# A change to a kernel

A Trainium2 kernel in raw Bass. Each change is traced through the code before it is run; then its result is given, and at the end why.

## The inputs

From the reference program:

~~~python
D_MODEL = 1024
BATCH = 1
SEQ = 512
DEPTH = 2
MEM_LEN = 256
EPS = 1e-6
ROPE_THETA = 500000.0
Q_BLOCK = 128
DIFF_HEADS = 8
DIFF_HEAD_DIM = 64
DIFF_V_DIM = 2 * DIFF_HEAD_DIM
DIFF_ROT_DIM = DIFF_HEAD_DIM // 4
DIFF_QK_WIDTH = DIFF_HEADS * 2 * DIFF_HEAD_DIM
DIFF_V_WIDTH = DIFF_HEADS * DIFF_V_DIM
DIFF_LAMBDA_STD = 0.1
MLA_HEADS = 8
MLA_Q_LORA = 512
MLA_KV_LORA = 256
MLA_NOPE_DIM = 64
MLA_ROPE_DIM = 32
MLA_V_DIM = 64
MLA_QK_DIM = MLA_NOPE_DIM + MLA_ROPE_DIM
MLA_V_WIDTH = MLA_HEADS * MLA_V_DIM
CROSS_HEADS = 4
CROSS_HEAD_DIM = 128
CROSS_WIDTH = CROSS_HEADS * CROSS_HEAD_DIM
N_BRANCHES = 3
FFN_HIDDEN = -(-8 * D_MODEL // (3 * 256)) * 256
IN_SIZES = (DIFF_QK_WIDTH, DIFF_QK_WIDTH, DIFF_V_WIDTH, MLA_Q_LORA, MLA_KV_LORA, MLA_ROPE_DIM, CROSS_WIDTH, N_BRANCHES * D_MODEL)
IN_COLS = sum(IN_SIZES)
IN_SPLIT_POINTS = tuple(sum(IN_SIZES[:j + 1]) for j in range(len(IN_SIZES) - 1))
kernel_name = "hybrid_diffattn_mla_memxattn_gated_trunk"
def setup_inputs(seed: int = 0) -> dict:
    key = jax.random.key(seed)
    ks = iter(jax.random.split(key, 32))
    def w(shape):
        return jax.random.normal(next(ks), shape, jnp.float32) * (shape[-2] ** -0.5)
    def gain(shape):
        return 1.0 + 0.02 * jax.random.normal(next(ks), shape, jnp.float32)
    x = jax.random.normal(next(ks), (BATCH, SEQ, D_MODEL), jnp.float32)
    mem = jax.random.normal(next(ks), (BATCH, MEM_LEN, D_MODEL), jnp.float32)
    offsets = jax.random.randint(next(ks), (BATCH, 1), 0, 1024, dtype=jnp.int32)
    positions = offsets + jnp.arange(SEQ, dtype=jnp.int32)[None, :]
    return {
        "x": x,
        "mem": mem,
        "positions": positions,
        "attn_norm_w": gain((DEPTH, D_MODEL)),
        "w_in": w((DEPTH, D_MODEL, IN_COLS)),
        "diff_lambda": DIFF_LAMBDA_STD * jax.random.normal(next(ks), (DEPTH, 4, DIFF_HEAD_DIM), jnp.float32),
        "diff_subln_w": gain((DEPTH, DIFF_V_DIM)),
        "w_o_diff": w((DEPTH, DIFF_V_WIDTH, D_MODEL)),
        "mla_q_norm_w": gain((DEPTH, MLA_Q_LORA)),
        "mla_w_uq": w((DEPTH, MLA_Q_LORA, MLA_HEADS * MLA_QK_DIM)),
        "mla_kv_norm_w": gain((DEPTH, MLA_KV_LORA)),
        "mla_w_ukv": w((DEPTH, MLA_KV_LORA, MLA_HEADS * (MLA_NOPE_DIM + MLA_V_DIM))),
        "w_o_mla": w((DEPTH, MLA_V_WIDTH, D_MODEL)),
        "mem_norm_w": gain((DEPTH, D_MODEL)),
        "w_mem_kv": w((DEPTH, D_MODEL, 2 * CROSS_WIDTH)),
        "w_o_cross": w((DEPTH, CROSS_WIDTH, D_MODEL)),
        "w_out": w((DEPTH, D_MODEL, D_MODEL)),
        "ffn_norm_w": gain((DEPTH, D_MODEL)),
        "w_gate_up": w((DEPTH, D_MODEL, 2 * FFN_HIDDEN)),
        "w_down": w((DEPTH, FFN_HIDDEN, D_MODEL)),
        "final_norm_w": gain((D_MODEL,)),
    }
def setup_inputs(seed=0):
    import zlib
    import numpy as np
    out = dict(_drawn_inputs(seed))
    spreads = {}
    factors = {'attn_norm_w': 2.793,
     'diff_subln_w': 4.478,
     'mla_q_norm_w': 8.0,
     'mla_kv_norm_w': 8.0,
     'mem_norm_w': 8.0,
     'ffn_norm_w': 2.901,
     'final_norm_w': 2.949}
    for name, (base, spread) in spreads.items():
        noise = np.random.default_rng([zlib.crc32(name.encode()), seed]).standard_normal(out[name].shape)
        drawn = base * np.exp(spread * noise) if base else spread * noise
        out[name] = __import__('jax').numpy.asarray(drawn.astype(out[name].dtype))
    for name, factor in factors.items():
        out[name] = (out[name] * factor).astype(out[name].dtype)
    return out
~~~

## The kernel

This version passes the check below. Parts that the changes do not touch are left out, as marked.

~~~python
import math
from contextlib import ExitStack
import numpy as np
import concourse.bass as bass
from concourse import mybir
F32 = mybir.dt.float32
F32R = mybir.dt.float32r
BF16 = mybir.dt.bfloat16
I32 = mybir.dt.int32
ACT = mybir.ActivationFunctionType
ALU = mybir.AluOpType
AX = mybir.AxisListType
P = 128
D = 1024
SEQ = 512
MEM = 256
# ... lines 17 to 19 left out
KD = D // P
NT = SEQ // P
NM = MEM // P
HEADS = 8
CROSS = 4
ROT_D, ROT_M = 16, 32
Q_LORA, KV_LORA = 512, 256
QT, KVT = Q_LORA // P, KV_LORA // P
# ... lines 28 to 33 stand in the diff
C_DQ, C_DK, C_DV, C_CQ, C_CKV, C_KR, C_XQ, C_GATE = 0, 1024, 2048, 3072, 3584, 3840, 3872, 4384
MASKED = -3.0e38
# ... lines 36 to 39 left out
GATES_N, GATES_A, GATES_Z, GATES_B, GATES_L = 0, 1, 4, 5, 19
NOPE, ROPE_M, V_M = 64, 32, 64
CAUSAL = NT * (NT + 1) // 2 * P
G_ATTN, G_FFN, G_MEM, G_Q, G_KV, G_SUB, G_LAM, G_N = 0, 8, 16, 24, 28, 30, 31, 32
# ... lines 44 to 47 left out
class Tally:
    def __init__(self, sem, by, before=1, **stages):
        self.sem, self.by, self.start, total = sem, by, {}, 0
        for name, (per, steps) in stages.items():
            self.start[name] = (total, per)
            total += per * steps
        self.total, self.before = total, before
    def at(self, layer, stage, step=0, k=0):
        base, per = self.start[stage]
        return layer * self.total + step * per + (self.before + base + k)
    def index(self, layer, stage, step=0, k=0):
        base, per = self.start[stage]
        return layer * self.total + step * per + (base + k)
    def end(self, layers):
# ... lines 62 to 68 stand in the diff
            return ctx.enter_context(nc.semaphore(name))
        def bank(name):
            return ctx.enter_context(nc.psum_tensor(name, [P, 512], F32))
        cursor = [(nc.sbuf_base + 2047) // 2048 * 2048]
        def here(name, shape, dt=F32):
            t = nc.alloc_sbuf_tensor_at(name, shape, dt, offset=cursor[0])
            size = int(np.prod(shape[1:])) * (2 if dt == BF16 else 4)
            cursor[0] += (size + 31) // 32 * 32
            return t
# ... lines 78 to 86 left out
        h_hi = here("h_hi", [P, KD, SEQ], F32R)
        h_lo = here("h_lo", [P, KD, SEQ], F32R)
        raw = [here(f"raw{s}", [P, KD * P]) for s in range(2)]
        w_hi = [here(f"w_hi{s}", [P, KD * P], F32R) for s in range(4)]
        w_lo = [here(f"w_lo{s}", [P, KD * P], F32R) for s in range(4)]
        tables_d = here("tables_d", [P, 2, SEQ])
        cos_d, sin_d = tables_d[:, 0, :], tables_d[:, 1, :]
        cos_m, sin_m = (here(n, [P, SEQ]) for n in ("cos_m", "sin_m"))
        x_sum_at = cursor[0]
        x_sum = here("x_sum", [P, SEQ])
        rstd_x = nc.alloc_sbuf_tensor_at("rstd_x", [P, SEQ], F32, offset=x_sum_at)
# ... lines 98 to 104 left out
        ident = here("ident", [P, P])
        ident_b = here("ident_b", [P, P], BF16)
        mask_b = here("mask_b", [P, 2, P], BF16)
        ones = here("ones", [P, P])
        ones_r = here("ones_r", [P, P], F32R)
        gains = here("gains", [P, P])
        gl = here("gl", [P, G_N])
# ... lines 112 to 117 stand in the diff
        assert cursor[0] <= nc.sbuf_usable_end, (cursor[0], nc.sbuf_usable_end)
        def at(name, offset, shape, dt=F32):
            return nc.alloc_sbuf_tensor_at(name, shape, dt, offset=base + offset)
        KB = 1024
        outs = at("outs", 0, [P, 16, SEQ])
        outs_lo = at("outs_lo", 0, [P, 16, SEQ], F32R)
# ... lines 124 to 131 stand in the diff
        cq_hi = at("cq_hi", 32 * KB, [P, QT, SEQ], F32R)
        cq_lo = at("cq_lo", 40 * KB, [P, QT, SEQ], F32R)
        ckv_hi = at("ckv_hi", 48 * KB, [P, KVT, SEQ], F32R)
        ckv_lo = at("ckv_lo", 52 * KB, [P, KVT, SEQ], F32R)
        T = 56 * KB
# ... lines 137 to 146 left out
        mkT = at("mkT", T + 34 * KB, [P, SEQ])
# ... lines 148 to 187 left out
        y_out = nc.alloc_sbuf_tensor_at("y_out", [P, NT, D], F32, offset=h_at)
        proj = [bank("proj0"), bank("proj1")]
        score = [bank("score0"), bank("score1"), bank("score2")]
        flip = [bank("flip0"), bank("flip1")]
        att = bank("att")
# ... lines 193 to 198 stand in the diff
        assert sum(per * steps for per, steps in SLOTS.values()) % 4 == 0
        slot_lo = Tally(sem("slot_lo"), "pool", 2, **SLOTS)
        slot_done = Tally(sem("slot_done"), "pe", **SLOTS)
# ... lines 202 to 212 left out
        exp_done = Tally(sem("exp_done"), "act", C=(4, CROSS), B=(12, HEADS))
        prob_ready = Tally(sem("prob_ready"), "ve", C=(1, CROSS), B=(2, HEADS))
        FLIPS = dict(C=(4, CROSS), B=(7, HEADS))
        flip_full = Tally(sem("flip_full"), "pe", **FLIPS)
        flip_hi = Tally(sem("flip_hi"), "act", **FLIPS)
        flip_read = Tally(sem("flip_read"), "ve", **FLIPS)
        ATT = dict(C=(1, CROSS), B=(2, HEADS))
        att_full = Tally(sem("att_full"), "pe", **ATT)
        att_read = Tally(sem("att_read"), "ve", **ATT)
        kv_copied = Tally(sem("kv_copied"), "act", C=(2, CROSS))
        xq_copied = Tally(sem("xq_copied"), "ve", C=(1, CROSS))
        v_copied = Tally(sem("v_copied"), "ve", B=(1, HEADS))
        GATE = dict(N=(1, 1), A=(3, 1), Z=(1, 1), B=(2, HEADS - 1), L=(5, 1))
        gate_copied = Tally(sem("gate_copied"), "act", **GATE)
        gate_stored = [Tally(sem(f"gate_stored{b}"), "act", A=((32, 16)[b], 1), Z=((0, 16)[b], 1), B=(16, HEADS - 1), L=((48, 32)[b], 1)) for b in range(2)]
# ... lines 228 to 240 stand in the diff
        SQ = dict(C=(1, CROSS), F=(4, 2), H=(2, 4))
# ... lines 242 to 253 stand in the diff
        mem_loaded = Tally(sem("mem_loaded"), "act", H=(32, 1))
        memh_hi = Tally(sem("memh_hi"), "act", N1=(KD, 1))
        memh_lo = Tally(sem("memh_lo"), "ve", N1=(KD, 1))
# ... lines 257 to 277 left out
        pre_vec, mem_stored, tables_stored, mem_scaled, rope_ready = (sem(n) for n in ("pre_vec", "mem_stored", "tables_stored", "mem_scaled", "rope_ready"))
        x_moved, x_squared, mem_copied = (sem(n) for n in ("x_moved", "x_squared", "mem_copied"))
# ... lines 280 to 293 stand in the diff
        ]
        def ring(stage, s, e=0):
            first, per = slot_done.start[stage]
            return (first + e * per + s) % 4
        def of_head(n, k):
            return ("Z", 0, (8, 0, 7)[k]) if n == 0 else ("B", n - 1, (0, 1, 3)[k])
        V, Q, K = range(3)
# ... lines 301 to 317 left out
        def _(sp):
# ... lines 319 to 322 left out
            def slot(l, stage, step, s, *parts):
                sp.wait_ge(slot_lo.sem, slot_lo.at(l, stage, step, s - 1))
                assert len(parts) == 2
                half = ring(stage, s, step if stage == "B" else 0) % 2
                for col, src in parts:
                    n, width = src.shape[1], src.shape[2]
                    sp.dma_start(raw[half][:, col:col + n * width].rearrange("p (k n) -> p k n", k=n),
                                 src).then_inc(raw_full[half], 16)
            def tiles(w, l, k0, k1, col, width=P):
                v = w.rearrange("l (k p) n -> l p k n", p=P)
                v = v[l:l + 1] if isinstance(l, int) else v[bass.ds(l, 1)]
                v = v[:, :, k0:k1, bass.ds(col, width)]
                return v.rearrange("a p k n -> (a p) k n")
            def whole(w, l, col):
                return (0, tiles(w, l, 0, 4, col)), (4 * P, tiles(w, l, 4, 8, col))
# ... lines 338 to 346 left out
            def gate(l, i):
                return whole(w_in, l, C_GATE + i * P)
            for l in range(DEPTH):
# ... lines 350 to 355 left out
                slot(l, "N", 0, 1, *gate(l, GATES_N))
                if l == 0:
                    sp.dma_start(mem_in[:, :, :], mem[0, :, :].rearrange("(t p) d -> p t d", p=P)).then_inc(in_mem, 16)
                slot(l, "N", 0, 2, *whole(w_in, l, C_CQ))
                slot(l, "N", 0, 3, *whole(w_mem_kv, l, 0))
# ... lines 361 to 372 stand in the diff
                slot(l, "Z", 0, 3, *two_tiles(l, 2 * P))
                slot(l, "Z", 0, 4, *gate(l, GATES_Z))
                slot(l, "Z", 0, 5, *wide(l, 0))
                slot(l, "Z", 0, 6, *wide(l, HEADS * NOPE))
                slot(l, "Z", 0, 7, *whole(w_in, l, C_DK))
# ... lines 378 to 402 left out
                            slot(l, "H", jj, 4 * e + c, (0, tiles(w_down, l, k, k + 3, jj * (2 * P) + e * P)),
                                 (3 * P, tiles(w_down, l, k + 3, k + n, jj * (2 * P) + e * P)))
# ... lines 405 to 410 left out
        def _(pool):
# ... lines 412 to 444 left out
            def low(s):
                for c in range(0, KD * P, 2 * P):
                    cols = slice(c, c + 2 * P)
                    ins = g.tensor_tensor(w_lo[s][:, cols], raw[s % 2][:, cols], w_hi[s][:, cols].bitcast(F32), ALU.subtract)
# ... lines 449 to 454 left out
        def _(pe):
# ... lines 456 to 483 left out
            def sum_squares(l, stage, k, *tiles):
                pe.wait_ge(ssq_read.sem, ssq_read.at(l, stage, 0, k))
                for n, t in enumerate(tiles):
                    ins = mm(ssq[:, :], ones[:, :], t, start=n == 0, stop=n == len(tiles) - 1)
                ins.then_inc(ssq_full.sem, 1)
            def flip_bank(l, stage, step, k):
                pe.wait_ge(flip_read.sem, flip_read.at(l, stage, step, k - 1) if stage == "B" or k else flip_read.at(l, stage, step, 0))
                return flip_of(step, k) if stage == "B" else flip[k % 2]
            def causal_scores(l, h, n):
                pe.wait_ge(exp_done.sem, exp_done.at(l, "B", h, 4 * n))
# ... lines 494 to 509 left out
                    pe.wait_ge(prob_ready.sem, prob_ready.at(l, "B", h, n + 1))
# ... lines 511 to 520 left out
                pe.wait_ge(flip_read.sem, flip_read.at(l, "B", h, 7))
                pe.wait_ge(att_read.sem, att_read.at(l, "B", h, 1))
# ... lines 523 to 525 left out
                pe.wait_ge(flip_read.sem, flip_read.at(l, "B", h, 4))
                pe.wait_ge(att_read.sem, att_read.at(l, "B", h))
# ... lines 528 to 533 left out
                pe.wait_ge(v_copied.sem, v_copied.at(l, "B", h, 1))
# ... lines 535 to 540 left out
            def query_tiles(l, s, banks, frees):
                for n in range(2):
                    unit(l, "Z", 0, s, banks[n], frees[n], QT, cq_rhs, first=n * QT * P).then_inc((tile_done, slot_done)[n].sem, 1)
            def key_tiles(l, s, banks):
                w = ring("Z", s)
                pe.wait_ge(slot_lo.sem, slot_lo.at(l, "Z", 0, s + 1))
                pe.wait_ge(pair_lo.sem, pair_lo.at(l, "A", 0, QT + KVT))
                for n, b in enumerate(banks):
                    pe.wait_ge(uq_copied.sem, uq_copied.at(l, "Z", 0, n + 1))
# ... lines 550 to 555 stand in the diff
                for t, b in enumerate(banks):
                    pe.wait_ge(k_nope_copied.sem, k_nope_copied.at(l, "Z", 0, t + 1))
                    c = slice(t * P, (t + 1) * P)
                    product([(b[:, :], ckv_hi[:, k, c], ckv_lo[:, k, c], w_hi[w][:, 512 * k:512 * k + 512], w_lo[w][:, 512 * k:512 * k + 512])
                             for k in range(KVT)]).then_inc((tile_done if t < 3 else slot_done).sem, 1)
            def head_squares(l, h):
                pe.wait_ge(a_split.sem, a_split.at(l, "B", h, 1))
# ... lines 563 to 565 left out
                pe.wait_ge(mla_ready.sem, mla_ready.at(l, "B", h, 1))
                pe.wait_ge(mq_copied.sem, mq_copied.at(l, "B", h, 1))
                causal_scores(l, h, 0)
            def head(l, h):
# ... lines 570 to 572 left out
                unit(l, "B", h, 0, 0, (gate_copied, gate_copied.at(l, "B", h)) if h else (diff_ready, diff_ready.at(l, "B", 0, 2)),
                     KD, h_rhs, w=w(0)).then_inc(slot_done.sem, 1)
                if h:
                    pe.wait_ge(diff_ready.sem, diff_ready.at(l, "B", h, 2))
                    head_squares(l, h - 1)
                pe.wait_ge(qk_split.sem, qk_split.at(l, "B", h, 2))
                causal_scores(l, h, 1)
                causal_flip(l, h, 0, 0)
                unit(l, "B", h, 1, 1, (ssq_read, ssq_read.at(l, "B", h)) if h else (v_copied, v_copied.at(l, "B", 0, 1)),
                     KD, h_rhs, w=w(1)).then_inc(slot_done.sem, 1)
                causal_flip(l, h, 0, 1)
                causal_scores(l, h, 2)
                unit(l, "B", h, 2, 0, (v_copied, v_copied.at(l, "B", n, 1)), KD, h_rhs, w=w(2)).then_inc(slot_done.sem, 1)
                latent_attend(l, h)
                unit(l, "B", h, 3, 1, (diff_ready, diff_ready.at(l, "B", n, 1)), KD, h_rhs, w=w(3)).then_inc(slot_done.sem, 1)
# ... lines 588 to 590 left out
                unit(l, "B", h, 4, 0, None, 4, lambda k: h_rhs(k + 4), first=4 * P, start=False, w=w(4)).then_inc(slot_done.sem, 1)
# ... lines 592 to 595 left out
                def gate(i, b, free):
                    unit(l, "L", 0, i, b, free, KD, h_rhs).then_inc(slot_done.sem, 1)
                gate(0, 0, (gate_copied, gate_copied.at(l, "L")))
                pe.wait_ge(diff_ready.sem, diff_ready.at(l, "B", h, 2))
                head_squares(l, h - 1)
                pe.wait_ge(qk_split.sem, qk_split.at(l, "B", h, 2))
# ... lines 602 to 612 left out
                unit(l, "L", 0, 4, 0, None, 4, lambda k: h_rhs(k + 4), first=4 * P, start=False).then_inc(slot_done.sem, 1)
                causal_attend(l, h)
                pe.wait_ge(a_squared.sem, a_squared.at(l, "L", 0, 1))
                pe.wait_ge(gate_copied.sem, gate_copied.at(l, "L", 0, 4))
                pe.wait_ge(exp_done.sem, exp_done.at(l, "B", h + 1))
# ... lines 618 to 635 left out
                pe.wait_ge(kv_copied.sem, kv_copied.at(l, "C", i, 2))
                pe.wait_ge(xq_copied.sem, xq_copied.at(l, "C", i, 1))
                pe.wait_ge(exp_done.sem, exp_done.at(l, "C", i))
# ... lines 639 to 643 left out
                pe.wait_ge(prob_ready.sem, prob_ready.at(l, "C", i, 1))
# ... lines 645 to 650 left out
                pe.wait_ge(flip_read.sem, flip_read.at(l, "C", i, 4))
                pe.wait_ge(att_read.sem, att_read.at(l, "C", i))
# ... lines 653 to 655 left out
                pe.wait_ge(kv_copied.sem, kv_copied.at(l, "C", i, 2))
# ... lines 657 to 660 left out
                unit(l, "C", i, 0, 0, (kv_copied, kv_copied.at(l, "C", i + 1)), KD, h_rhs).then_inc(slot_done.sem, 1)
# ... lines 662 to 664 left out
                unit(l, "C", i, 3, 1, (kv_copied, kv_copied.at(l, "C", i + 1, 1)), KD, h_rhs).then_inc(slot_done.sem, 1)
# ... lines 666 to 684 left out
                     before=lambda k: pe.wait_ge(pair_lo.sem, pair_lo.at(l, "A", 0, k + 1 - KD))).then_inc(slot_done.sem, 1)
# ... lines 686 to 689 left out
                    pe.wait_ge(sq_added.sem, sq_added.at(l, "C"))
                    sum_squares(l, "N1", 0, x_sum[:, :])
                unit(l, "N", 0, 1, score[1], (oc_used, oc_used.at(l, "E")), KD, h_rhs).then_inc(slot_done.sem, 1)
# ... lines 693 to 700 left out
                unit(l, "N", 0, 2, 1, (tile_ready, tile_ready.at(l, "C")), KD, h_rhs).then_inc(slot_done.sem, 1)
                if l == 0:
                    pe.wait_ge(sq_added.sem, sq_added.at(l, "C"))
                    sum_squares(l, "N1", 0, x_sum[:, :])
                    pe.wait_ge(mem_copied, KD // 2)
                pe.wait_ge(memh_lo.sem, memh_lo.at(l, "N1", 0, KD))
                project_mem(l, "N", 0, 3, att, (att_read, att_read.at(l, "C")))
                project_mem(l, "N", 0, 4, score[0], (exp_done, exp_done.at(l, "C")))
                pe.wait_ge(gate_copied.sem, gate_copied.at(l, "N", 0, 1))
                flip_memory(l, 0)
            for l in range(DEPTH):
# ... lines 712 to 715 left out
                    project_mem(l, "C", i, 1, 1, (tile_ready, tile_ready.at(l, "C", i + 1)))
# ... lines 717 to 723 left out
                unit(l, "A", 0, 0, 0, (kv_copied, kv_copied.at(l, "C", CROSS)), KD, h_rhs).then_inc(slot_done.sem, 1)
                if l == 0:
                    pe.wait_ge(rope_ready, 1)
                    pe.wait_ge(flip_read.sem, flip_read.at(l, "C", i, 2))
                    flip_rope((0, 1))
                unit(l, "A", 0, 1, 1, (tile_ready, tile_ready.at(l, "C", CROSS)), KD, h_rhs).then_inc(slot_done.sem, 1)
                if l == 0:
                    flip_rope((2, 3))
                pe.wait_ge(sq_added.sem, sq_added.at(l, "F"))
                sum_squares(l, "A", 0, q_sum[:, :])
# ... lines 734 to 758 stand in the diff
                    head(l, h)
                last_head(l, HEADS - 1)
# ... lines 761 to 779 left out
                                pe.wait_ge(ssq_read.sem, ssq_read.at(l, "B", HEADS))
                                pe.wait_ge(gate_copied.sem, gate_copied.at(l, "L", 0, 5))
                            if e == 0:
                                pe.wait_ge(mix_split.sem, mix_split.at(l, "E", 0, k + 1))
                        unit(l, "F", jj, e, e % 2, (tile_ready, tile_ready.at(l, "F", jj, e - 1)), KD,
                             lambda k: (mix_hi[:, k, :], mix_lo[:, k, :]), before=mixed).then_inc(slot_done.sem, 1)
                unit(l, "G", 0, 0, 0, (tile_ready, tile_ready.at(l, "F", 1, 3)), KD, h_rhs,
                     before=lambda k: pe.wait_ge(pair_lo.sem, pair_lo.at(l, "F", 0, k + 1))).then_inc(slot_done.sem, 1)
                pe.wait_ge(sq_added.sem, sq_added.at(l, "H"))
# ... lines 789 to 802 left out
                    unit(l, "H", jj, 4 * e + c, e, (tile_ready, tile_ready.at(l, "H", jj, e - 1)) if c == 0 else None, n,
                         lambda q: (hid_hi[:, k + q, :], hid_lo[:, k + q, :]), start=c == 0, stop=c == 3).then_inc(slot_done.sem, 1)
# ... lines 805 to 829 left out
        def _(act):
# ... lines 831 to 841 left out
            def split_ahead(l, stage, step, s, e=0):
                n = slot_hi.index(l, stage, step, s)
                act.wait_ge(slot_done.sem, slot_done.at(l, stage, step, s))
                q = s + AHEAD
                w = ring(stage, q, e)
                act.wait_ge(raw_full[w % 2], n * 16 + (AHEAD * 16 + (16 if w % 2 else 32)))
                copy(w_hi[w][:, :], raw[w % 2][:, :]).then_inc(slot_hi.sem, 1)
            def copy_gate(l, stage, step, s, b, k):
                t = gate_stored[k % 2]
                act.wait_ge(slot_done.sem, slot_done.at(l, stage, step, s + 1))
                act.wait_ge(t.sem, t.at(l, stage, step, 16 * (k // 2)))
                copy(gate_out[k % 2][:, :], proj[b][:, :]).then_inc(gate_copied.sem, 1)
            def store_gate(l, stage, step, k, i, first=0):
                act.wait_ge(gate_copied.sem, gate_copied.at(l, stage, step, k - first + 1))
                act.dma_start(gate_scratch[bass.ds(i, 1), :, :].rearrange("a p n -> (a p) n"), gate_out[k % 2][:, :]).then_inc(gate_stored[k % 2].sem, 16)
# ... lines 857 to 877 left out
                    act.wait_ge(att_full.sem, att_full.at(l, "B", h, n))
# ... lines 879 to 883 left out
                act.wait_ge(att_full.sem, att_full.at(l, "B", h))
# ... lines 885 to 887 left out
                    act.wait_ge(tile_done.sem, tile_done.at(l, "Z", 0, s))
                else:
                    act.wait_ge(slot_done.sem, slot_done.at(l, "Z", 0, s + 1))
# ... lines 891 to 893 left out
                    act.wait_ge(tile_done.sem, tile_done.at(l, "Z", 0, k + 4))
# ... lines 895 to 911 left out
            def rms(l, stage, step, k, sums=ssq, r=rstd):
                act.wait_ge(ssq_full.sem, ssq_full.at(l, stage, step, k + 1))
                sc.activation(r[:, :], sums[:, :], ACT.Ln, bias=eps[:, 0:1]).then_inc(ssq_read.sem, 1)
                act.wait_ge(ssq_read.sem, ssq_read.at(l, stage, step, k + 1))
                sc.activation(r[:, :], r[:, :], ACT.Exp, scale=-0.5).then_inc(rms_ready.sem, 1)
            def pair_high(l, stage, k, dst, step=0):
                act.wait_ge(pair_ready.sem, pair_ready.at(l, stage, step, k + 1))
                copy(dst, pair[:, k % 2, :]).then_inc(pair_hi.sem, 1)
# ... lines 920 to 1061 left out
            def new_layer(l):
# ... lines 1063 to 1080 left out
                act.dma_start(gate_scratch[GATES_N, :, :], gate_n_raw[:, :]).then_inc(gate_n_stored.sem, 16)
                if l == 0:
                    for f, b in enumerate(mem_bank):
                        act.wait_ge(memh_lo.sem, memh_lo.at(l, "N1", 0, 2 * f + 2))
                        copy(mem_n[:, 2 * f:2 * f + 2, :].rearrange("p k n -> p (k n)"), b[:, :]).then_inc(mem_copied, 1)
                    act.wait_ge(mem_copied, KD // 2)
                    act.dma_start(mem_scratch[:, :, :], mem_n[:, :, :]).then_inc(mem_stored, 16)
# ... lines 1088 to 1093 stand in the diff
                out_cross(l, "N", 0, 4, score[0], vT[:, 0:MEM], MEM)
                split_ahead(l, "N", 0, 4)
                memory_high(l, 0)
            for l in range(DEPTH):
# ... lines 1098 to 1109 left out
                i = CROSS - 1
                cross_step(l, i)
                split_ahead(l, "A", 0, 0)
                if l == 0:
# ... lines 1114 to 1146 stand in the diff
                query_nope(l, 2, 3, 0, att)
                query_nope(l, 3, 3, 1, proj[1])
                split_ahead(l, "Z", 0, 4)
                copy_gate(l, "Z", 0, 4, 0, 1)
# ... lines 1151 to 1250 left out
        def _(ve):
# ... lines 1252 to 1258 left out
            def chain(ins):
                state["n"] += 1
                ins.then_inc(vec_step.sem, 1)
                ve.wait_ge(vec_step.sem, state["origin"] + state["n"])
# ... lines 1263 to 1266 left out
            def rope(dst, src, rows, cos, sin, mask, last):
                ve.wait_ge(last[0].sem, last[1])
                v.tensor_tensor(mid[rows, :], src[rows, :], cos[rows, :], ALU.mult)
                chain(v.stream_shuffle(rot[rows, :], src[rows, :], mask))
                chain(v.tensor_tensor(rot[rows, :], rot[rows, :], sin[rows, :], ALU.mult))
                return v.tensor_tensor(dst[rows, :], mid[rows, :], rot[rows, :], ALU.add)
            def query_low(l, h):
                for k, (q, hi, lo) in enumerate(((q1, slice(0, 64), slice(64, P)), (q2, slice(64, P), slice(0, 64)))):
                    ve.wait_ge(qk_hi.sem, qk_hi.at(l, "B", h, k + 1))
                    ins = v.tensor_tensor(q[lo, :], mid[hi, :], q[hi, :].bitcast(F32), ALU.subtract)
# ... lines 1277 to 1317 left out
            def query_rope(l, r, b):
                if r == 0:
                    ve.wait_ge(tile_done.sem, tile_done.at(l, "Z", 0, 1))
                else:
                    ve.wait_ge(slot_done.sem, slot_done.at(l, "Z", 0, 2))
                    ve.wait_ge(mla_ready.sem, mla_ready.at(l, "Z", 0, 1))
                dst = gate_in[:, 4 + r, :]
                v.tensor_tensor(dst, b[:, :], cos_m[:, :], ALU.mult)
                chain(v.stream_shuffle(rot[:, :], b[:, :], SHUF_M))
                chain(v.tensor_tensor(rot[:, :], rot[:, :], sin_m[:, :], ALU.mult))
                v.tensor_tensor(dst, dst, rot[:, :], ALU.add).then_inc(mla_ready.sem, 1)
# ... lines 1329 to 1340 left out
            def out_qk(l, h, which, b, last=None):
                stage, step, s = of_head(h, which)
                ve.wait_ge(slot_done.sem, slot_done.at(l, stage, step, s + 1))
                last = last or (qk_split, qk_split.at(l, "B", h, 1 if which == K else 0))
                rope(mid, b, slice(0, P), cos_d, sin_d, SHUF_D, last).then_inc(diff_ready.sem, 1)
            def rms(l, stage, k):
                ve.wait_ge(rms_ready.sem, rms_ready.at(l, stage, 0, k + 1))
            def newton(r, cols=SEQ):
                w = square[:, 0:cols]
                chain(v.tensor_tensor(w, r[:, 0:cols], r[:, 0:cols], ALU.mult))
                chain(v.scalar_tensor_tensor(w, ssq[:, 0:cols], EPS, w, ALU.add, ALU.mult))
                chain(v.tensor_scalar(w, w, -0.5, 1.5, ALU.mult, ALU.add))
                return v.tensor_tensor(r[:, 0:cols], r[:, 0:cols], w, ALU.mult)
            def norm(l, stage, k0, src, gain, n, hi, lo):
                def low(k):
                    ve.wait_ge(pair_hi.sem, pair_hi.at(l, stage, 0, k0 + k + 1))
                    v.tensor_tensor(lo[:, k, :], pair[:, (k0 + k) % 2, :], hi[:, k, :].bitcast(F32), ALU.subtract).then_inc(pair_lo.sem, 1)
                for k in range(n):
                    if k >= 2:
                        ve.wait_ge(pair_lo.sem, pair_lo.at(l, stage, 0, k0 + k - 1))
                    v.scalar_tensor_tensor(pair[:, (k0 + k) % 2, :], src[:, k, :], gl[:, gain + k:gain + k + 1], rstd[:, :],
                                           ALU.mult, ALU.mult).then_inc(pair_ready.sem, 1)
                    if k:
                        low(k - 1)
                low(n - 1)
# ... lines 1366 to 1544 left out
            def new_layer(l):
                begin(l, "N1")
                v.tensor_copy(gl[:, :], gains[:, l * G_N:(l + 1) * G_N]).then_inc(gl_ready.sem, 1)
                ve.wait_ge(gl_ready.sem, gl_ready.at(l, "N1", 0, 1))
                if l:
                    for k in range(KD):
                        ve.wait_ge(memh_hi.sem, memh_hi.at(l, "N1", 0, k + 1))
# ... lines 1552 to 1558 stand in the diff
                out_cq(l, 0, "N", 0, 2)
                if l == 0:
                    rope_rows()
                memory_low(l, 0)
            for l in range(DEPTH):
# ... lines 1564 to 1573 left out
                i = CROSS - 1
                begin(l, "C", i)
# ... lines 1576 to 1599 stand in the diff
                else:
                    ve.wait_ge(mem_loaded.sem, mem_loaded.at(l, "H"))
# ... lines 1602 to 1611 stand in the diff
                for t, b in enumerate((flip[0], flip[1], att, proj[1])):
                    latent_value_low(l, t, b)
                out_qk(l, 0, K, proj[0])
                key_low(l, 0)
                out_v(l, 0, 1)
                maxima(l, "B", 0, 0, "m", MLA_SCALE)
                values_low(l, 0)
                end("P")
                for h in range(HEADS - 1):
                    head(l, h)
                last_head(l, HEADS - 1)
# ... lines 1623 to 1699 left out
def kernel(**inputs):
# ... lines 1701 to 1706 left out
    arrays, args = {}, []
    for name in names:
# ... lines 1709 to 1717 left out
        args.append(nc.dram_tensor(f"in_{name}", a.shape, mybir.dt.from_np(a.dtype), kind="ExternalInput").ap())
    args.append(nc.dram_tensor("out", (1, SEQ, D), F32, kind="ExternalOutput").ap())
    args.append(nc.dram_tensor("mem_scratch", (P, KD, MEM), F32, kind="Internal").ap())
# ... lines 1721 to 1726 stand in the diff
~~~

## The check

Each version is built for the chip and then run in the instruction-level simulator with its race detector on. The run must end, and the outputs must be finite and agree with the reference within bounds. A version can fail by a data race, a semaphore race, a deadlock, NaN or inf, wrong values, a read of memory that it has not written, or a refusal by the build. The simulator fills memory that was never written with NaN and refuses most reads of bytes that still belong to an earlier tile. The race detector takes semaphore waits and drains, with what follows from them, as order. Queue order serves between TensorE's matmuls and transposes, except in the row-tile case below; on another engine it does not order a compute instruction's write after an earlier compute instruction's read, whatever the distance. It also counts as data races, when nothing orders them, two engines on one PSUM bank and 32-partition quadrant, reads included; two matmuls from different row tiles of one tiling mode into one bank and quadrant; and two Pool instructions in which different Q7 cores both read or both write the same 16 partitions, the cores being counted from each operand's start partition. A wait on an engine's compute instruction covers its earlier compute instructions. Most reads of SBUF or PSUM bytes last written under another tensor's name are refused, padding included.

## Change 1, to the kernel above

~~~diff
--- before.py
+++ after.py
@@ -28,6 +28,7 @@
 FFN = 2816
 FT = FFN // P
 DOWN = (6, 6, 5, 5)
+KV_ROWS = ((0, 3), (3, 3), (6, 2))
 DIFF_SCALE = 64 ** -0.5
 MLA_SCALE = 96 ** -0.5
 CROSS_SCALE = 128 ** -0.5
@@ -62,7 +63,7 @@
         return self.before + layers * self.total
 def build_trunk(nc, x, mem, positions, attn_norm_w, w_in, diff_lambda, diff_subln_w, w_o_diff,
                 mla_q_norm_w, mla_w_uq, mla_kv_norm_w, mla_w_ukv, w_o_mla, mem_norm_w, w_mem_kv,
-                w_o_cross, w_out, ffn_norm_w, w_gate_up, w_down, final_norm_w, out, mem_scratch, table_scratch, x_scratch, gate_scratch):
+                w_o_cross, w_out, ffn_norm_w, w_gate_up, w_down, final_norm_w, out, mem_scratch, table_scratch, x_scratch, gate_scratch, rstd_scratch):
     ctx = ExitStack()
     with ctx:
         def sem(name):
@@ -112,6 +113,7 @@
         stat = {k: [here(f"{n}_{k}", [P, NT]) for n in ("top", "bias", "total", "inv")]
                 for k in ("m", "d1", "d2")}
         lam_scale = here("lam_scale", [P, NT])
+        rstd_n, rstd_n2, kv_mean, kv_scale = (here(n, [P, NT]) for n in ("rstd_n", "rstd_n2", "kv_mean", "kv_scale"))
         warm = here("warm", [P, 1])
         eps = here("eps", [P, 1])
         pool_mark = here("pool_mark", [P, 4])
@@ -124,8 +126,8 @@
         mv = at("mv", 0, [P, HEADS, NT, P], F32R)
         mem_hi = at("mem_hi", 0, [P, KD, MEM], F32R)
         mem_lo = at("mem_lo", 8 * KB, [P, KD, MEM], F32R)
-        ckv_raw = at("ckv_raw", 0, [P, KVT, SEQ])
-        ckv_sq = at("ckv_sq", 4 * KB, [P, KVT, SEQ])
+        kv_nat = at("kv_nat", 0, [P, NT, KV_LORA + ROPE_M])
+        kv_square = at("kv_square", 6 * KB, [P, NT, KV_LORA])
         cq_raw = at("cq_raw", 16 * KB, [P, QT, SEQ])
         q_sum = nc.alloc_sbuf_tensor_at("q_sum", [P, SEQ], F32, offset=rstd_at)
         mem_n = at("mem_n", 88 * KB, [P, KD, MEM])
@@ -193,6 +195,7 @@
         ssq = score[2]
         x_bank = [flip[0], flip[1], att, score[0], score[1], proj[1]]
         mem_bank = [flip[0], flip[1], att, score[0]]
+        kv_bank = [score[0], score[1], flip[0], flip[1]]
         raw_full = [sem("raw_full0"), sem("raw_full1")]
         SLOTS = dict(N=(5, 1), C=(4, CROSS - 1), A=(6, 1), Z=(9, 1), B=(5, HEADS - 1), L=(5, 1), E=(8, 2), F=(4, 2), G=(4, FT // 2), H=(8, 4))
         slot_hi = Tally(sem("slot_hi"), "act", **SLOTS)
@@ -228,13 +231,13 @@
         gate_n_stored = Tally(sem("gate_n_stored"), "act", N=(16, 1))
         gate_loaded = [Tally(sem(f"gate_loaded{b}"), "act", E=(96, 2)) for b in range(2)]
         gate_scaled = Tally(sem("gate_scaled"), "ve", E=(12, 2))
-        mla_ready = Tally(sem("mla_ready"), "ve", A=(1, 1), Z=(2, 1), B=(1, HEADS))
+        mla_ready = Tally(sem("mla_ready"), "ve", Z=(3, 1), B=(1, HEADS))
         diff_ready = Tally(sem("diff_ready"), "ve", B=(2, HEADS))
         qk_hi = Tally(sem("qk_hi"), "act", B=(6, HEADS))
         qk_split = Tally(sem("qk_split"), "ve", B=(2, HEADS))
         x_stored = Tally(sem("x_stored"), "act", N1=(16, 1))
         x_loaded = Tally(sem("x_loaded"), "act", E=(16, 1))
-        SSQ = dict(N1=(1, 1), A=(2, 1), B=(1, HEADS), N2=(1, 1))
+        SSQ = dict(N1=(1, 1), A=(1, 1), B=(1, HEADS), N2=(1, 1))
         ssq_full = Tally(sem("ssq_full"), "pe", **SSQ)
         ssq_read = Tally(sem("ssq_read"), "act", **SSQ)
         rms_ready = Tally(sem("rms_ready"), "act", **SSQ)
@@ -242,12 +245,19 @@
         tile_ready = Tally(sem("tile_ready"), "ve", **SQ)
         sq_done = Tally(sem("sq_done"), "act", **SQ)
         sq_added = Tally(sem("sq_added"), "ve", 2, **SQ)
-        ckv_copied = Tally(sem("ckv_copied"), "ve", A=(2, 1))
-        ckv_squared = Tally(sem("ckv_squared"), "act", A=(2, 1))
+        rstd_done = Tally(sem("rstd_done"), "ve", N1=(1, 1))
+        rstd_stored = Tally(sem("rstd_stored"), "act", N=(16, 1))
+        rstd_loaded = Tally(sem("rstd_loaded"), "act", A=(16, 1))
+        kv_done = Tally(sem("kv_done"), "pe", A=(3, 1))
+        kv_squared = Tally(sem("kv_squared"), "act", A=(4, 1))
+        kv_meaned = Tally(sem("kv_meaned"), "ve", A=(1, 1))
+        kv_rooted = Tally(sem("kv_rooted"), "act", A=(2, 1))
+        kv_ready = Tally(sem("kv_ready"), "ve", Z=(NT, 1))
+        kv_flipped = Tally(sem("kv_flipped"), "pe", Z=(3, 1))
         a_squared = Tally(sem("a_squared"), "act", B=(2, HEADS - 1), L=(1, 1))
         a_split = Tally(sem("a_split"), "ve", B=(1, HEADS - 1))
         NORM = dict(A=(QT + KVT, 1), F=(4, 2), H=(2, 4))
-        pair_ready = Tally(sem("pair_ready"), "ve", **NORM)
+        pair_ready = Tally(sem("pair_ready"), "ve", A=(QT, 1), F=(4, 2), H=(2, 4))
         pair_hi = Tally(sem("pair_hi"), "act", KD + 1, **NORM)
         pair_lo = Tally(sem("pair_lo"), "ve", KD + 1, **NORM)
         gl_ready = Tally(sem("gl_ready"), "ve", N1=(1, 1))
@@ -280,14 +290,14 @@
         rope_flipped, rope_read = sem("rope_flipped"), sem("rope_read")
         y_ready, y_flipped, y_copied, y_rstd, stored = (sem(n) for n in ("y_ready", "y_flipped", "y_copied", "y_rstd", "stored"))
         y_scaled = [sem("y_scaled0"), sem("y_scaled1")]
-        vec_step = Tally(sem("vec_step"), "ve", N1=(5, 1), C=(2, CROSS), A=(3, 1), P=(10, 1), B=(12, HEADS - 1), L=(7, 1),
+        vec_step = Tally(sem("vec_step"), "ve", N1=(4, 1), C=(2, CROSS), A=(1, 1), P=(13, 1), B=(12, HEADS - 1), L=(7, 1),
                          E=(4, 2), N2=(4, 1), G=(2, FT // 2))
         tallies = [
             sq_done, sq_added, slot_hi, slot_done, tile_done, uq_copied, k_nope_copied, mv_high, mv_split, mq_copied, low_copied, om_done, score_full, bias_ready,
             exp_done, prob_ready, flip_full, flip_hi, flip_read, att_full, att_read, kv_copied,
             mla_ready, diff_ready, qk_hi, qk_split, x_stored, x_loaded, mem_loaded, xq_copied, v_copied, gate_copied, *gate_stored, gate_n_stored,
-            *gate_loaded, gate_scaled, ssq_full, ssq_read, rms_ready, tile_ready, ckv_copied,
-            ckv_squared, a_squared, a_split, pair_ready, pair_hi, pair_lo, gl_ready, memh_hi, memh_lo,
+            *gate_loaded, gate_scaled, ssq_full, ssq_read, rms_ready, tile_ready, rstd_done, rstd_stored, rstd_loaded, kv_done,
+            kv_squared, kv_meaned, kv_rooted, kv_ready, kv_flipped, a_squared, a_split, pair_ready, pair_hi, pair_lo, gl_ready, memh_hi, memh_lo,
             outs_split_hi, outs_split, sig_ready, od_used, om_used, oc_used, mix_ready,
             mix_split_hi, mix_split, gate_read, silu_sig, gate_used, hid_ready, hid_split_hi, hid_split,
             vec_step,
@@ -361,12 +371,11 @@
                 slot(l, "N", 0, 4, *whole(w_mem_kv, l, 512))
                 with sp.Fori(0, CROSS - 1) as i:
                     cross_slots(l, i)
-                slot(l, "A", 0, 0, *whole(w_in, l, C_CKV))
-                slot(l, "A", 0, 1, *gate(l, GATES_A))
-                slot(l, "A", 0, 2, *whole(w_in, l, C_CKV + P))
-                slot(l, "A", 0, 3, *gate(l, GATES_A + 1))
-                slot(l, "A", 0, 4, (0, tiles(w_in, l, 0, 4, C_KR - 64, 96)), (4 * 96, tiles(w_in, l, 4, 8, C_KR - 64, 96)))
-                slot(l, "A", 0, 5, *gate(l, GATES_A + 2))
+                for i in range(3):
+                    slot(l, "A", 0, i, *gate(l, GATES_A + i))
+                for s, (k, n) in enumerate(KV_ROWS):
+                    slot(l, "A", 0, 3 + s, (0, tiles(w_in, l, k, k + n - 1, C_CKV, KV_LORA + ROPE_M)),
+                         ((n - 1) * (KV_LORA + ROPE_M), tiles(w_in, l, k + n - 1, k + n, C_CKV, KV_LORA + ROPE_M)))
                 slot(l, "Z", 0, 0, *whole(w_in, l, C_DQ))
                 slot(l, "Z", 0, 1, *two_tiles(l, HEADS * NOPE))
                 slot(l, "Z", 0, 2, *two_tiles(l, 0))
@@ -550,6 +559,30 @@
                     c = [slice(512 * k + n * P, 512 * k + (n + 1) * P) for k in range(KVT)]
                     product([(b[:, :], w_hi[w][:, c[k]], w_lo[w][:, c[k]], ckv_hi[:, k, :], ckv_lo[:, k, :])
                              for k in range(KVT)]).then_inc((tile_done if n < 3 else slot_done).sem, 1)
+            def latent_keys(l, banks):
+                width = KV_LORA + ROPE_M
+                pe.wait_ge(exp_done.sem, exp_done.at(l, "B", 0))
+                pe.wait_ge(flip_read.sem, flip_read.at(l, "B", 0))
+                for s, (k0, n) in enumerate(KV_ROWS):
+                    w = ring("A", 3 + s)
+                    pe.wait_ge(slot_lo.sem, slot_lo.at(l, "A", 0, 4 + s))
+                    for t, b in enumerate(banks):
+                        c = slice(t * P, (t + 1) * P)
+                        for k in range(n):
+                            o, m, first = b[:, 0:width], slice(k * width, (k + 1) * width), k0 + k == 0
+                            mm(o, h_hi[:, k0 + k, c], w_hi[w][:, m], start=first, stop=False)
+                            mm(o, h_lo[:, k0 + k, c], w_hi[w][:, m], start=False, stop=False)
+                            ins = mm(o, h_hi[:, k0 + k, c], w_lo[w][:, m], start=False, stop=k0 + k == KD - 1)
+                        if s == 2 and t < 3:
+                            ins.then_inc(kv_done.sem, 1)
+                    ins.then_inc(slot_done.sem, 1)
+            def flip_keys(l):
+                pe.wait_ge(kv_ready.sem, kv_ready.at(l, "Z", 0, NT))
+                pe.wait_ge(ssq_read.sem, ssq_read.at(l, "A", 0, 1))
+                for n, (b, c0, c1) in enumerate(((score[1], 0, P), (score[2], P, 2 * P), (score[0], 2 * P - NOPE, 2 * P + ROPE_M))):
+                    for t in range(NT):
+                        ins = nc.tensor.transpose(b[0:c1 - c0, t * P:(t + 1) * P], kv_nat[:, t, c0:c1], ident[:, :])
+                    ins.then_inc(kv_flipped.sem, 1)
             def value_tiles(l, s, banks):
                 w = ring("Z", s)
                 pe.wait_ge(slot_lo.sem, slot_lo.at(l, "Z", 0, s + 1))
@@ -734,25 +767,23 @@
                 if l == 0:
                     pe.wait_ge(rope_read, 4)
                 cross_flip(l, i)
-                unit(l, "A", 0, 2, 0, (ckv_copied, ckv_copied.at(l, "A", 0, 1)), KD, h_rhs).then_inc(slot_done.sem, 1)
+                unit(l, "A", 0, 2, 0, (gate_copied, gate_copied.at(l, "A", 0, 1)), KD, h_rhs).then_inc(slot_done.sem, 1)
                 cross_attend(l, i)
-                unit(l, "A", 0, 3, 1, (gate_copied, gate_copied.at(l, "A", 0, 1)), KD, h_rhs).then_inc(slot_done.sem, 1)
-                unit(l, "A", 0, 4, 0, (ckv_copied, ckv_copied.at(l, "A", 0, 2)), KD, h_rhs, width=96).then_inc(slot_done.sem, 1)
-                unit(l, "A", 0, 5, 1, (gate_copied, gate_copied.at(l, "A", 0, 2)), KD, h_rhs).then_inc(slot_done.sem, 1)
-                pe.wait_ge(ckv_squared.sem, ckv_squared.at(l, "A", 0, 2))
-                sum_squares(l, "A", 1, ckv_sq[:, 0, :], ckv_sq[:, 1, :])
-                unit(l, "Z", 0, 0, score[0], (exp_done, exp_done.at(l, "B", 0)), KD, h_rhs).then_inc(slot_done.sem, 1)
+                latent_keys(l, kv_bank)
+                unit(l, "Z", 0, 0, 1, (gate_copied, gate_copied.at(l, "A", 0, 2)), KD, h_rhs).then_inc(slot_done.sem, 1)
                 pe.wait_ge(pair_lo.sem, pair_lo.at(l, "A", 0, QT))
-                query_tiles(l, 1, (score[1], proj[0]), (None, (mla_ready, mla_ready.at(l, "A", 0, 1))))
-                query_tiles(l, 2, (flip[0], flip[1]), ((flip_read, flip_read.at(l, "B", 0)), None))
-                query_tiles(l, 3, (att, proj[1]), ((att_read, att_read.at(l, "B", 0)), (gate_copied, gate_copied.at(l, "A", 0, 3))))
-                unit(l, "Z", 0, 4, 0, (mla_ready, mla_ready.at(l, "Z", 0, 2)), KD, h_rhs).then_inc(slot_done.sem, 1)
+                query_tiles(l, 1, (proj[0], att), ((gate_copied, gate_copied.at(l, "A", 0, 3)), (att_read, att_read.at(l, "B", 0))))
+                flip_keys(l)
+                query_tiles(l, 2, (flip[0], flip[1]), (None, None))
+                query_tiles(l, 3, (att, proj[1]), ((mla_ready, mla_ready.at(l, "Z", 0, 2)), (diff_ready, diff_ready.at(l, "B", 0, 1))))
+                unit(l, "Z", 0, 4, 0, (mla_ready, mla_ready.at(l, "Z", 0, 1)), KD, h_rhs).then_inc(slot_done.sem, 1)
                 key_tiles(l, 5, (flip[0], flip[1], att, proj[1]))
                 value_tiles(l, 6, (flip[0], flip[1], att, proj[1]))
                 unit(l, "Z", 0, 7, 0, (gate_copied, gate_copied.at(l, "Z", 0, 1)), KD, h_rhs).then_inc(slot_done.sem, 1)
                 unit(l, "Z", 0, 8, 1, (mv_split, mv_split.at(l, "Z", 0, 4)), KD, h_rhs).then_inc(slot_done.sem, 1)
                 pe.wait_ge(ssq_read.sem, ssq_read.at(l, "B", 0))
-                pe.wait_ge(diff_ready.sem, diff_ready.at(l, "B", 0, 1))
+                pe.wait_ge(pair_lo.sem, pair_lo.at(l, "A", 0, QT + KVT))
+                pe.wait_ge(mla_ready.sem, mla_ready.at(l, "Z", 0, 3))
                 latent_scores(l, 0)
                 flip_values(l, 0)
                 for h in range(HEADS - 1):
@@ -1088,6 +1119,8 @@
                 rms(l, "N1", 0, 0, r=rstd_x)
                 split_ahead(l, "N", 0, 2)
                 split_ahead(l, "N", 0, 3)
+                act.wait_ge(rstd_done.sem, rstd_done.at(l, "N1", 0, 1))
+                act.dma_start(rstd_scratch[:, :], rstd_x[0:1, :]).then_inc(rstd_stored.sem, 16)
                 squares(l, "C", 0, 0, cq_raw[:, 0, :])
                 out_cross(l, "N", 0, 3, att, kT[:, 0:MEM], MEM)
                 act.wait_ge(mem_stored, 16)
@@ -1114,33 +1147,41 @@
                     act.wait_ge(rope_read, 2)
                     act.dma_start(table_scratch[:, :, :], tables_d[:, :, :]).then_inc(tables_stored, 16)
                 act.wait_ge(x_stored.sem, x_stored.at(l, "N1", 0, 16))
-                def ckv_square(j):
-                    act.wait_ge(ckv_copied.sem, ckv_copied.at(l, "A", 0, j + 1))
-                    sc.activation(ckv_sq[:, j, :], ckv_raw[:, j, :], ACT.Square, scale=float(KV_LORA) ** -0.5).then_inc(ckv_squared.sem, 1)
-                ckv_square(0)
+                copy_gate(l, "A", 0, 0, 0, 0)
                 split_ahead(l, "A", 0, 1)
-                copy_gate(l, "A", 0, 1, 1, 0)
+                store_gate(l, "A", 0, 0, GATES_A)
+                act.wait_ge(rstd_stored.sem, rstd_stored.at(l, "N", 0, 16))
+                act.dma_start(rstd_n[:, :], rstd_scratch[0, :].rearrange("(t p) -> p t", p=P), allow_slow_non_contiguous=True).then_inc(rstd_loaded.sem, 16)
+                copy_gate(l, "A", 0, 1, 1, 1)
                 split_ahead(l, "A", 0, 2)
-                store_gate(l, "A", 0, 0, GATES_A)
+                store_gate(l, "A", 0, 1, GATES_A + 1)
                 cross_high(l, i)
                 rms(l, "A", 0, 0)
-                split_ahead(l, "A", 0, 3)
                 for k in range(QT):
                     pair_high(l, "A", k, cq_hi[:, k, :])
-                ckv_square(1)
-                copy_gate(l, "A", 0, 3, 1, 1)
+                copy_gate(l, "A", 0, 2, 0, 2)
+                split_ahead(l, "A", 0, 3)
+                store_gate(l, "A", 0, 2, GATES_A + 2)
                 split_ahead(l, "A", 0, 4)
-                store_gate(l, "A", 0, 1, GATES_A + 1)
                 split_ahead(l, "A", 0, 5)
-                copy_gate(l, "A", 0, 5, 1, 2)
-                rms(l, "A", 0, 1)
+                for t, b in enumerate(kv_bank):
+                    if t < 3:
+                        act.wait_ge(kv_done.sem, kv_done.at(l, "A", 0, t + 1))
+                    else:
+                        act.wait_ge(slot_done.sem, slot_done.at(l, "A", 0, 6))
+                    sc.activation(kv_square[:, t, :], b[:, 0:KV_LORA], ACT.Square, scale=float(KV_LORA) ** -0.5,
+                                  accum_out=kv_mean[:, t:t + 1]).then_inc(kv_squared.sem, 1)
                 split_ahead(l, "Z", 0, 0)
-                store_gate(l, "A", 0, 2, GATES_A + 2)
-                for k in range(KVT):
-                    pair_high(l, "A", QT + k, ckv_hi[:, k, :])
+                act.wait_ge(kv_meaned.sem, kv_meaned.at(l, "A", 0, 1))
+                sc.activation(kv_scale[:, :], kv_mean[:, :], ACT.Ln, bias=eps[:, 0:1]).then_inc(kv_rooted.sem, 1)
+                act.wait_ge(kv_rooted.sem, kv_rooted.at(l, "A", 0, 1))
+                sc.activation(kv_scale[:, :], kv_scale[:, :], ACT.Exp, scale=-0.5).then_inc(kv_rooted.sem, 1)
                 split_ahead(l, "Z", 0, 1)
                 query_high(l, 0)
                 split_ahead(l, "Z", 0, 2)
+                for k in range(KVT):
+                    act.wait_ge(kv_flipped.sem, kv_flipped.at(l, "Z", 0, k + 1))
+                    sc.activation(ckv_hi[:, k, :], score[1 + k][:, :], ACT.Copy, scale=gl[:, G_KV + k:G_KV + k + 1]).then_inc(pair_hi.sem, 1)
                 query_nope(l, 0, 2, 0, flip[0])
                 query_nope(l, 1, 2, 1, flip[1])
                 split_ahead(l, "Z", 0, 3)
@@ -1552,7 +1593,8 @@
                         v.scalar_tensor_tensor(mem_lo[:, k, :], mem_n[:, k, :], gl[:, G_MEM + k:G_MEM + k + 1],
                                                mem_hi[:, k, :].bitcast(F32), ALU.mult, ALU.subtract).then_inc(memh_lo.sem, 1)
                 rms(l, "N1", 0)
-                chain(newton(rstd_x))
+                newton(rstd_x).then_inc(rstd_done.sem, 1)
+                ve.wait_ge(rstd_done.sem, rstd_done.at(l, "N1", 0, 1))
                 chain(v.memset(q_sum[:, :], 0.0))
                 end("N1")
                 out_xq(l, "N", 0)
@@ -1576,24 +1618,16 @@
                 cross_prob(l, i)
                 end("C")
                 begin(l, "A")
-                def out_ckv(j):
-                    ve.wait_ge(slot_done.sem, slot_done.at(l, "A", 0, 2 * j + 1))
-                    v.tensor_tensor(ckv_raw[:, j, :], proj[0][:, :], rstd_x[:, :], ALU.mult).then_inc(ckv_copied.sem, 1)
-                out_ckv(0)
                 if l == 0:
                     rope_tables()
                 cross_low(l, i)
                 rms(l, "A", 0)
-                out_ckv(1)
                 norm(l, "A", 0, cq_raw, G_Q, QT, cq_hi, cq_lo)
                 cross_out(l, i)
-                ve.wait_ge(slot_done.sem, slot_done.at(l, "A", 0, 5))
-                chain(rope(mkT, proj[0], slice(64, 96), cos_m, sin_m, SHUF_M, (pair_lo, pair_lo.at(l, "A", 0, QT))))
-                v.tensor_tensor(mkT[64:96, :], mkT[64:96, :], rstd_x[64:96, :], ALU.mult).then_inc(mla_ready.sem, 1)
-                ve.wait_ge(mla_ready.sem, mla_ready.at(l, "A", 0, 1))
-                rms(l, "A", 1)
-                ve.wait_ge(ckv_squared.sem, ckv_squared.at(l, "A", 0, 2))
-                norm(l, "A", QT, ckv_raw, G_KV, KVT, ckv_hi, ckv_lo)
+                ve.wait_ge(rstd_loaded.sem, rstd_loaded.at(l, "A", 0, 16))
+                chain(v.tensor_tensor(rstd_n2[:, :], rstd_n[:, :], rstd_n[:, :], ALU.mult))
+                ve.wait_ge(kv_squared.sem, kv_squared.at(l, "A", 0, 4))
+                v.tensor_tensor(kv_mean[:, :], kv_mean[:, :], rstd_n2[:, :], ALU.mult).then_inc(kv_meaned.sem, 1)
                 end("A")
                 if l == 0:
                     ve.wait_ge(tables_stored, 16)
@@ -1602,10 +1636,23 @@
                 begin(l, "P")
                 v.tensor_tensor(cos_d, cos_d, rstd_x[:, :], ALU.mult)
                 chain(v.tensor_tensor(sin_d, sin_d, rstd_x[:, :], ALU.mult))
-                out_qk(l, 0, Q, score[0], (pair_lo, pair_lo.at(l, "A", 0, QT + KVT)))
+                ve.wait_ge(kv_rooted.sem, kv_rooted.at(l, "A", 0, 2))
+                chain(v.tensor_tensor(kv_scale[:, :], kv_scale[:, :], rstd_n[:, :], ALU.mult))
+                for t, b in enumerate(kv_bank):
+                    v.tensor_scalar(kv_nat[:, t, 0:KV_LORA], b[:, 0:KV_LORA], kv_scale[:, t:t + 1], None, ALU.mult)
+                    v.tensor_scalar(kv_nat[:, t, KV_LORA:KV_LORA + ROPE_M], b[:, KV_LORA:KV_LORA + ROPE_M],
+                                    rstd_n[:, t:t + 1], None, ALU.mult).then_inc(kv_ready.sem, 1)
+                out_qk(l, 0, Q, proj[1], (pair_lo, pair_lo.at(l, "A", 0, QT)))
                 query_low(l, 0)
-                query_rope(l, 0, score[1])
-                query_rope(l, 1, proj[0])
+                query_rope(l, 0, proj[0])
+                query_rope(l, 1, att)
+                for k in range(KVT):
+                    ve.wait_ge(pair_hi.sem, pair_hi.at(l, "A", 0, QT + k + 1))
+                    v.scalar_tensor_tensor(ckv_lo[:, k, :], score[1 + k][:, :], gl[:, G_KV + k:G_KV + k + 1], ckv_hi[:, k, :].bitcast(F32),
+                                           ALU.mult, ALU.subtract).then_inc(pair_lo.sem, 1)
+                ve.wait_ge(kv_flipped.sem, kv_flipped.at(l, "Z", 0, 3))
+                ve.wait_ge(mla_ready.sem, mla_ready.at(l, "Z", 0, 2))
+                rope(mkT, score[0], slice(64, 96), cos_m, sin_m, SHUF_M, (qk_split, qk_split.at(l, "B", 0, 1))).then_inc(mla_ready.sem, 1)
                 v.memset(k1_lo[64:P, :].bitcast(F32), 0.0)
                 v.memset(k2_lo[0:64, :].bitcast(F32), 0.0)
                 latent_rows(l, 0)
@@ -1721,6 +1768,7 @@
     args.append(nc.dram_tensor("table_scratch", (P, 2, SEQ), F32, kind="Internal").ap())
     args.append(nc.dram_tensor("x_scratch", (P, KD, SEQ), F32, kind="Internal").ap())
     args.append(nc.dram_tensor("gate_scratch", (GATES, P, SEQ), F32, kind="Internal").ap())
+    args.append(nc.dram_tensor("rstd_scratch", (1, SEQ), F32, kind="Internal").ap())
     build_trunk(nc, *args)
     r = run_bass_kernel_spmd(nc, [arrays], core_ids=[0])
     return r.results[0]["out"]
~~~

### Trace

1. Inventory, in diff order.
 - `KV_ROWS`, `rstd_scratch` and four `[P, NT]` SBUF tensors (128 bytes) are added.
 - `kv_nat` (bytes 0–4607) and `kv_square` (6144–10239) replace `ckv_raw` and `ckv_sq`.
 - `kv_bank` = score0, score1, flip0, flip1.
 - Tallies: `mla_ready` Z=3, SSQ A=1, `pair_ready` A=QT, nine new ones, `vec_step` N1=4, A=1, P=13.
 - SP: the A slots become three gates and three row-slabs of width 288.
 - PE: `latent_keys` and `flip_keys` are added, and the A/Z units change banks.
 - ACT: rstd store and load, reordered gates, squares with `accum_out`, Ln/Exp, scaled ckv copies.
 - VE: `rstd_done`, mean times rstd², `kv_nat`, `ckv_lo`, a moved key rope.

2. Slots. `C_CKV`=3584 plus 288 ends at 3872 = `C_XQ`, so the slab holds CKV and KR. For n=3 the parts fill raw columns 0–575 and 576–863; for n=2, 0–287 and 288–575. All lie below 1024. A keeps six slots starting at 17, so rings are (17+3+s)%4 = 0, 1, 2. `latent_keys` waits `slot_lo.at(l, "A", 0, 4 + s)`, which counts its own slab. `slot_done` rises once per slab, giving six. In s=2, t=0..2 raise `kv_done` and t=3 raises `slot_done`, matching ACT's waits of 1, 2, 3 and then `slot_done` 6.

3. Accumulation. Is `start` right across slabs? Each of the four banks starts at k0+k=0 only and stops at 7; the four tiles have separate banks, so no `first_mm` clears another open group. Output is [128, 288], within a bank.

4. Step counts. N1 loses `chain(newton(...))`: newton's three and the memset make 4. A held a chained rope (3); now it has one chain for `rstd_n2`. P gains one for `kv_scale` and two inside rope: 13. `mla_ready` moves its one A increment into Z, keeping its total. `pair_hi` and `pair_lo` still get QT+KVT increments, the last two from the new ckv loops.

5. rstd through DRAM. Newton's last write raises `rstd_done`; ACT waits it, stores row 0, waits `rstd_stored` 16, loads, and VE waits `rstd_loaded` 16. The Trainium skill's DMA page makes the full 16 the sign that data landed. For layer 1, VE's wait on the first load comes before its next `rstd_done`, so the scratch rewrite is ordered. Could ACT block VE at `rstd_done`? The following `squares(l, "C", 0, 0, ...)` needs a VE tile produced later still, so no new cycle arises.

6. Gates. A0 is on proj0, A1 on proj1, A2 on proj0 after gate_copied 1; copies use k=0, 1, 2 with banks 0, 1, 0. Stores put 32 on `gate_stored[0]` and 16 on `[1]`, as declared. Z0 takes proj1 after gate_copied 2; query tile 0 takes proj0 after 3.

7. `latent_keys` banks. Score0 and score1 are freed by `exp_done` at B,0; flip0 and flip1 by `flip_read` at B,0. ACT squares bank t only after PE's last matmul there. Those writes lie over `mem_hi` and `mem_lo`, whose PE readers come earlier in PE's program, so `kv_done` covers them. `kv_nat` is written after `kv_squared` 4, after the same readers.

8. Mean. Square with scale 1/16 accumulates mean(raw²); VE multiplies by rstd²; Ln(+eps) and Exp(-0.5) give the root; VE multiplies by rstd. Token t*128+p matches the load `"(t p) -> p t"`. `kv_rooted` orders Exp after Ln and VE after both; the in-place `kv_scale` product is chained before its use.

9. `flip_keys`. `kv_ready` 4 covers VE's reads of all four kv banks, and ACT's through `kv_squared`. Score2 (`ssq`) is freed by `ssq_read` A,1. The third transpose takes columns 192–287, so the rope key stands at rows 64–95 of score0. All columns read were written under `kv_nat`.

10. Readers of the flips. ACT reads score1 after `kv_flipped` 1; VE reads it after that copy's `pair_hi`, while ACT is on score2. The banks differ. Later PE score use follows `pair_lo` QT+KVT and `mla_ready` Z 3. `key_tiles` waits both `pair_lo` counts.

11. Query banks. Att is freed by `mla_ready` 2, proj1 by `diff_ready` 1, proj0 for Z4 by `mla_ready` 1; `query_rope` reads proj0 then att, in that order. Flip0 and flip1 rely on the `kv_ready` wait just before.

12. Deadlock. VE: `kv_nat`, Q rope, `query_low`, query ropes, `ckv_lo`. ACT: Ln/Exp, `query_high`, `split_ahead` Z2, ckv copies. PE: Z0, query tiles 1, `flip_keys`, query tiles 2. The flips need `kv_ready`, already issued by VE, and ACT's Z2 split needs query tiles 1, placed before the flips. No loop closes.

13. Moved rope. Its shuffle overwrites `rot` after the query ropes read it: `mla_ready` Z 2 closes that. `mid` was read by `query_low`, and `qk_split` 1 closes that. PE reads `mkT` after `mla_ready` Z 3.

14. Does anything order the key rope's last add, which reads `mid[64:96]` and `rot[64:96]`, before `out_qk(l, 0, K, proj[0])` rewrites them? The latter waits `qk_split` 1 (earlier) and `slot_done` of Z7. PE waits `mla_ready` Z 3 only after Z8, so that path does not serve. `latent_rows(l, 0)` stands between. It is left out. If it consumes the rope rows in `gate_in`, it may hold a wait on `mla_ready`: if worded as `at(l, "B", h)` that is now 3 and covers the add; if worded as Z 2 it does not. The printed lines do not decide this.

15. Weighing. Counts, banks, addresses and arithmetic close. The riskiest place is step 14, possible but not established; among certain new accesses the riskiest is the reuse of score0, closed by `mla_ready.at(l, "Z", 0, 3)`. The forecast is that the version passes, with a data race on `mid` and `rot` as the main alternative.

Verdict before the run: it passes the check (chance of passing: 64 in 100).

### Result

The version failed with a data race.

~~~text
RaceCondition: Single-core race (core 0)
WRITE(mid_136) without proper synchronization with prior op READ(mid_136) which is DVE instruction #200, but this WRITE is only synchronized with DVE instructions through #199.
Prior Instruction I-12242 : DVE TensorTensor wait:S[vec_step]>=24 out=[dt.float32@mkT_129_set+32768:[[512, 32], [1, 512]]] in=[dt.float32@mid_136_set+32768:[[512, 32], [1, 512]], dt.float32@rot_135_set+32768:[[512, 32], [1, 512]]] op=AluOpType.add  update:S[mla_ready]++1
Current Instruction I-12259 : DVE TensorTensor wait:S[qk_split]>=2 out=[dt.float32@mid_136_set:[[512, 128], [1, 512]]] in=[dt.float32@proj0_set:[[512, 128], [1, 512]], dt.float32@tables_d_70_set:[[1024, 128], [1, 512]]] op=AluOpType.mult 
~~~

## Trying a fix

Step 14 found it: prior DVE #200 (I-12242) is the key rope's unchained add; current I-12259 is out_qk's K multiply, whose qk_split>=2 covers only #199. A wait on mla_ready Z 3 directly after the rope orders both mid and rot, before any later mla_ready increment.

~~~diff
--- before.py
+++ after.py
@@ -1654,4 +1654,5 @@
                 ve.wait_ge(mla_ready.sem, mla_ready.at(l, "Z", 0, 2))
                 rope(mkT, score[0], slice(64, 96), cos_m, sin_m, SHUF_M, (qk_split, qk_split.at(l, "B", 0, 1))).then_inc(mla_ready.sem, 1)
+                ve.wait_ge(mla_ready.sem, mla_ready.at(l, "Z", 0, 3))
                 v.memset(k1_lo[64:P, :].bitcast(F32), 0.0)
                 v.memset(k2_lo[0:64, :].bitcast(F32), 0.0)
~~~

The Vector engine now waits for its own third Z increment, so the add's reads of mid and rot precede the K rope's writes. That increment is already issued, so no cycle forms; no vec_step count and no space total changes. What remains is a second fault hidden behind this one, in later Z work or in layer 1, where left-out lines meet the new banks and tensors. A pass is the likelier outcome. Chance of passing: 77 in 100.

The patched version passed the check.

The run confirms that this wait orders the accesses; it was not run on a chip. It removes the reported race and keeps the whole change, but also holds the two memsets and `latent_rows(l, 0)` behind the key rope's add. A wait just before `out_qk(l, 0, K, proj[0])` would order the same pair, and it would serve only if the left-out lines between do not write `mid` or `rot`. "whose qk_split>=2 covers only #199" is false: `query_low` raises that count before the key rope, and #199 is covered by the rope's inner `chain`.

## Why change 1 failed

The check's rule decides: queue order on VectorE does not order a write after an earlier read. Before the change the key rope stood in stage A inside `chain(...)`, whose wait covered its last add, and `ve.wait_ge(mla_ready.sem, mla_ready.at(l, "A", 0, 1))` followed. Both went with the move.

On a chip probably only the checker objects (not run). The Trainium skill's VectorE page measures stale same-engine reads after writes, cured by one intervening operation, and two memsets stand between here; it does not measure a write after a read.

The trace in hindsight. Step 14 named the right pair and saw that neither the `qk_split` wait nor PE's path served. It then left the verdict to a possible wait in `latent_rows`, and step 15 forecast a pass. No printed line ordered the two accesses, so the printed lines already pointed to a data race.

Step 4 counted the outer `chain` of the old place without asking which reads it had covered. The new bare `.then_inc(mla_ready.sem, 1)` has no VectorE wait in print before the K rope.

For `mid` and `rot`, step 13 checked only accesses before the moved rope. Its claims about those, and about PE's later read of `mkT`, do not conflict with the runs. The `rot` half named in step 15 is covered in the patched version by the same new wait.

To carry over. When a helper that uses shared scratch is moved on an engine other than TensorE, check its last read against the next write of that scratch, and list the waits dropped at its old place. A default wait chosen for the old order may now be met too early.
